# Gated linear attention layer, then windowed sink attention layer, in split fp32

A Trainium2 kernel in raw Bass, and a series of changes to it. Each change is traced through the code, then its result is given.

The activations stay in `XH` and `XL`, a high and a low part, and each weight block of 256 columns arrives in four units, which `act` and `dve` split into `WHI` and `WLO` for the matmuls on `pe`. `evac` scales each finished block, or adds a residual to it, on the way from `PS` into `stageT`, and `sp` stores it, some blocks by way of transposes into `stageN`. Between the projections, the first layer updates a decayed state per head in chunks of 64 rows, and the second runs a softmax with sinks over 128 keys. In that softmax `dve` takes maxima and sums in `st2`, `act` takes exponentials, `pool` normalises, and `pe` transposes and multiplies by the values. Each engine runs its own stream, and counting semaphores order the hand-overs between streams and within one.

## The inputs

The reference program's inputs, by name, type and shape:

~~~text
x: float32 [1, 1024, 2048]
a_norm: float32 [1, 2048]
a_w_in: float32 [1, 2048, 6160]
a_w_alpha_up: float32 [1, 16, 1024]
a_b_alpha: float32 [1, 1024]
a_out_norm: float32 [1, 512]
a_w_out: float32 [1, 2048, 2048]
kv_norm: float32 [2048]
w_kv: float32 [2048, 512]
k_norm: float32 [64]
b_norm: float32 [1, 2048]
b_w_in: float32 [1, 2048, 4096]
b_q_norm: float32 [1, 64]
b_sinks: float32 [1, 32]
b_w_out: float32 [1, 2048, 2048]
~~~

## The kernel

This version passes the check below. Parts that the changes do not touch are left out, as marked.

~~~python
import concourse.bass as bass
from concourse import mybir
from contextlib import ExitStack
F32 = mybir.dt.float32
F32R = mybir.dt.float32r
ALU = mybir.AluOpType
ACT = mybir.ActivationFunctionType
AX = mybir.AxisListType
def trunk_kernel(nc, x, a_norm, a_w_in, a_w_alpha_up, a_b_alpha, a_out_norm, a_w_out,
                 kv_norm, w_kv, k_norm, b_norm, b_w_in, b_q_norm, b_sinks, b_w_out, out):
    P = 128
    SEQ, D = x.shape[1], x.shape[2]
    KT = D // P
    ST = SEQ // P
    HALF = 512
    NH = SEQ // HALF
    UK, BC = 4, 256
    NU = KT // UK
    CT = BC // P
    CHUNK = 64
    GH, DK, DV = 4, 256, 512
    RANK = a_w_alpha_up.shape[1]
    TAU = 16.0
    HD = 64
    KVH = 4
    QCT = 4
    EPS = 1e-6
    NQ, NK_, NV_, NG_ = GH * DK // BC, GH * DK // BC, GH * DV // BC, GH * DV // BC
# ... lines 29 to 36 left out
    END = OB0 + D // BC
    def scratch(name, shape):
        return nc.dram_tensor(name, shape, F32).ap()
# ... lines 40 to 51 left out
    with ctx:
        def sb(name, shape, dt=F32):
            return ctx.enter_context(nc.sbuf_tensor(name, shape, dt))
        def sem(name):
            return ctx.enter_context(nc.semaphore(name))
        XH = sb("XH", [P, KT, SEQ], F32R)
        XL = sb("XL", [P, KT, SEQ], F32R)
        WRAW = sb("WRAW", [P, NU, UK, BC])
        WHI = sb("WHI", [P, 2, UK, BC], F32R)
        WLO = sb("WLO", [P, 2, UK, BC], F32R)
        RSTD = sb("RSTD", [P, SEQ])
        WORK = sb("WORK", [P, 10240])
# ... lines 64 to 66 left out
        NR = 3 * KT + DV // P + GH * DK // P + 2
# ... lines 68 to 81 left out
        PS = ctx.enter_context(nc.psum_tensor("PS", [P, 8, 512], F32))
# ... lines 83 to 181 left out
        NCONST = 11
        block = ctx.enter_context(nc.Block())
        def weights(w, b, u):
            return w[u * UK * P:(u + 1) * UK * P, bass.ds(b * BC, BC)].rearrange("(k p) c -> p k c", p=P)
        wa_in_w, wa_out_w, wb_in_w, wb_out_w = a_w_in[0], a_w_out[0], b_w_in[0], b_w_out[0]
        @block.sync
        def _(sp):
            def load_w(w, nb, b, first=False):
                for u in range(NU):
                    load_unit(w, nb, b, u, first)
            def load_unit(w, nb, b, u, first=False):
                if not first:
                    sp.wait_ge(w_lo, (nb - 1) * NU + u + 1)
                sp.dma_start(WRAW[:, u], weights(w, b, u)).then_inc(w_in[u], 16)
            def store_T(dst, nb, b):
                sp.wait_ge(out_ready, nb + 1)
                sp.dma_start(dst[bass.ds(b * BC, BC), :].rearrange("(i p) s -> p i s", p=P),
                             stageT).then_inc(stored, 16)
            def store_N(dst, nb, b):
                sp.wait_ge(out_ready, nb + 1)
                sp.dma_start(dst[:, bass.ds(b * BC, BC)].rearrange("(s p) c -> p s c", p=P),
                             stageN).then_inc(stored, 16)
            def store_x(i):
                t, q = i // 4, i % 4
                sp.wait_ge(x_cp, i + 1)
                sp.dma_start(xT_s[q * 4 * P:(q + 1) * 4 * P, t * P:(t + 1) * P].rearrange("(k p) s -> p k s", p=P),
                             xraw[:, i % 4]).then_inc(x_st[i % 4], 16)
# ... lines 209 to 238 left out
            for nb in range(KA0, VA0):
                load_w(wa_in_w, nb, nb)
                if nb > KA0:
                    sp.wait_ge(l_ready, 2 * (nb - KA0))
                else:
                    sp.wait_ge(al_ok, 2)
                for r in range(2):
                    sp.dma_start(wup[32 * r:32 * r + RANK, :],
                                 a_w_alpha_up[0][:, (nb - KA0) * DK:(nb - KA0 + 1) * DK]).then_inc(up_in, 16)
                if nb == KA0:
                    store_T(qa_s, nb - 1, nb - 1)
                else:
                    store_N(ka_s, nb - 1, nb - 1 - KA0)
            load_w(wa_in_w, VA0, VA0)
            store_N(ka_s, VA0 - 1, VA0 - 1 - KA0)
            with sp.Fori(VA0 + 1, GA0 + 1) as nb:
                load_w(wa_in_w, nb, nb)
# ... lines 256 to 260 left out
            store_T(ga_s, OA0 - 1, NG_ - 1)
            sp.wait_ge(stored, 16 * OA0)
            def load_head(t, h, first):
                if not first:
                    sp.wait_ge(o_pe, 8 * (t - 1) + 2 * h + 2)
                else:
                    sp.wait_ge(s_zero, 1)
                sp.dma_start(gq[:, h], qa_s[h * DK:(h + 1) * DK, bass.ds(t * P, P)]
                             .rearrange("(i p) s -> p i s", p=P)).then_inc(qkv_in[h], 16)
                sp.dma_start(gk[:, h], ka_s[bass.ds(t * P, P), h * DK:(h + 1) * DK]).then_inc(qkv_in[h], 16)
                sp.dma_start(gv[:, h], va_s[bass.ds(t * P, P), h * DV:(h + 1) * DV]).then_inc(qkv_in[h], 16)
                if not (first and h < 2):
                    sp.wait_ge(o_gt, 4 * t + h - 1)
                sp.dma_start(gg[:, h % 2], ga_s[h * DV:(h + 1) * DV, bass.ds(t * P, P)]
                             .rearrange("(i p) s -> p i s", p=P)).then_inc(gg_in[h % 2], 16)
            for h in range(GH):
                load_head(0, h, True)
            with sp.Fori(1, ST) as t:
                for h in range(GH):
                    load_head(t, h, False)
            def load_res(src, nb, b, first, work_free=None):
                if first:
                    sp.wait_ge(*work_free)
                else:
                    sp.wait_ge(acc_free, (nb + 1) * 4)
                sp.dma_start(bufA, src[bass.ds(b * BC, BC), :].rearrange("(i p) s -> p i s", p=P)
                             ).then_inc(res_in, 16)
            load_res(xT_s, OA0, 0, True, (o_lo, 4 * ST))
            with sp.Fori(OA0 + 1, KV0) as nb:
                load_w(wa_out_w, nb, nb - OA0)
                load_res(xT_s, nb, nb - OA0, False)
                store_T(x1_s, nb - 1, nb - (1 + OA0))
            sp.wait_ge(stored, 16 * (KV0 - 1))
            for pr in range(7):
                if pr > 0:
# ... lines 296 to 312 left out
            store_T(gb_s, OB0 - 1, D // BC - 1)
            sp.wait_ge(stored, 16 * OB0)
            sp.wait_ge(s_zero, 2)
            def load_att(t, h, first):
                if not first:
                    sp.wait_ge(s_gt, 8 * (t - 1) + 2 * h + 2)
                for c in range(2):
# ... lines 320 to 331 left out
                for c in range(2):
                    if first and c == 0:
                        sp.dma_start(sv_[64:128, h, c], vb_s[0:64, h * HD:(h + 1) * HD]).then_inc(att_in[h], 16)
                    else:
                        sp.dma_start(sv_[:, h, c], vb_s[bass.ds(t * P - 64 + 64 * c, P), h * HD:(h + 1) * HD]
                                     ).then_inc(att_in[h], 16)
            for h in range(KVH):
                load_att(0, h, True)
            with sp.Fori(1, ST) as t:
                for h in range(KVH):
                    load_att(t, h, False)
            load_res(x1_s, OB0, 0, True, (s_lo, 8 * ST))
            with sp.Fori(OB0 + 1, END) as nb:
                load_w(wb_out_w, nb, nb - OB0)
                load_res(x1_s, nb, nb - OB0, False)
                store_N(out2d, nb - 1, nb - (1 + OB0))
            store_N(out2d, END - 1, D // BC - 1)
            sp.wait_ge(stored, 16 * END)
        @block.gpsimd
        def _(pool):
            nc.gpsimd.memset(ident[:, :], 0.0).then_inc(zeroed, 1)
            nc.gpsimd.memset(ones[:, :], 1.0).then_inc(zeroed, 1)
            nc.gpsimd.memset(pair[:, :], 1.0).then_inc(zeroed, 1)
            nc.gpsimd.memset(eps_t[:, :], EPS).then_inc(zeroed, 1)
            pool.wait_ge(zeroed, 4)
            nc.gpsimd.affine_select(out=ident[:, :], in_=ident[:, :], compare_op=ALU.not_equal, fill=1.0, base=0,
                                    pattern=[[-1, P]], channel_multiplier=1).then_inc(zeroed, 1)
            nc.gpsimd.affine_select(out=pair[:, 64:128], in_=pair[:, 64:128], compare_op=ALU.is_ge, fill=0.0,
                                    base=-64, pattern=[[0, 64]], channel_multiplier=1).then_inc(zeroed, 1)
            nc.gpsimd.affine_select(out=pair[:, 0:64], in_=pair[:, 0:64], compare_op=ALU.is_ge, fill=0.0,
                                    base=63, pattern=[[0, 64]], channel_multiplier=-1).then_inc(zeroed, 1)
            for i in range(4 * ST):
                t, q = i // 4, i % 4
                pool.wait_ge(x_cp, i + 1)
                dst = (slice(None), slice(4 * q, 4 * q + 4), slice(t * P, (t + 1) * P))
                nc.gpsimd.tensor_tensor(XL[dst], xraw[:, i % 4], XH[dst].bitcast(F32), ALU.subtract
                                        ).then_inc(x_lo, 1)
            pool.wait_ge(o_lo, 4 * ST)
            nc.gpsimd.memset(sqsum, 0.0).then_inc(sum_ok, 1)
            with pool.Fori(OA0, KV0) as nb:
                for i in range(CT):
                    if i == 0:
                        pool.wait_ge(sq_done, nb - OA0 + 1)
                    pool.wait_ge(sum_ok, (nb - OA0) * 2 + i + 1)
                    nc.gpsimd.tensor_tensor(sqsum, sqsum, bufB[:, i], ALU.add).then_inc(sum_ok, 1)
            def normalise(n, i):
                e = ex_[:, i % 2, 0:512].rearrange("p (g k) -> p g k", g=4)
                pool.wait_ge(s_sm, 3 * n + 3)
                if not isinstance(n, int) or n >= 2:
                    pool.wait_ge(s_tr, n - 1)
                nc.gpsimd.tensor_tensor(pr_[:, i % 2], e,
                                        st2[:, 8 + 4 * (i % 2):12 + 4 * (i % 2)].unsqueeze(2).to_broadcast([P, 4, P]),
                                        ALU.mult).then_inc(s_pr, 1)
            for i in range(8):
                normalise(i, i)
            with pool.Fori(1, ST) as t:
                for i in range(8):
                    normalise(8 * t + i, i)
        @block.scalar
        def _(act):
            def split_hi(nb, u, gain):
                act.wait_ge(w_in[u], 16 * (nb + 1))
                if isinstance(nb, int) and nb == 0 and u < 2:
                    pass
                elif u == 1:
                    act.wait_ge(acc_ready, 4 * nb)
                elif u >= 2:
                    act.wait_ge(unit_used, 3 * nb + u - 1)
                else:
                    act.wait_ge(unit_used, 3 * nb)
                if gain is None:
                    nc.scalar.copy(WHI[:, u % 2], WRAW[:, u]).then_inc(w_hi, 1)
                    return
                for k in range(UK):
                    g = gain[:, (u * UK + k) % gain.shape[1]:(u * UK + k) % gain.shape[1] + 1]
                    last = nc.scalar.activation(WHI[:, u % 2, k], WRAW[:, u, k], ACT.Copy, scale=g)
                last.then_inc(w_hi, 1)
            def splits(nb, gain, *us):
                for u in us:
                    split_hi(nb, u, gain)
            def copy_T(nb, tb):
                for g in range(4):
                    act.wait_ge(t_ready, 4 * tb + g + 1)
                    last = nc.scalar.copy(stageN[:, 2 * g:2 * g + 2, :],
                                          PS[:, 4 + g, :].rearrange("p (s c) -> p s c", s=2))
                    if g < 3:
                        last.then_inc(t_free, 1)
                last.then_inc(out_ready, 1)
            def square(nb, k):
                act.wait_ge(acc_free, 4 * nb + 8)
                nc.scalar.activation(bufB, stageT, ACT.Square).then_inc(sq_done, 1)
            def roots(nb, k):
                for j in range(4):
                    act.wait_ge(n_ready, 4 * k + j + 1)
                    last = nc.scalar.activation(bufA[:, j // 2, (j % 2) * HALF:(j % 2 + 1) * HALF], PS[:, 4 + j, :],
                                                ACT.Sqrt, scale=1.0 / HD, bias=eps_t[:, 0:1])
                last.then_inc(n_root, 1)
            def silu(nb, k):
                act.wait_ge(acc_free, 4 * nb + 8)
                nc.scalar.activation(stageT, stageT, ACT.Silu).then_inc(out_ready, 1)
            act.wait_ge(zeroed, 7)
            for t in range(ST):
                for q in range(4):
                    i = 4 * t + q
                    act.wait_ge(x_tr, i + 1)
                    nc.scalar.copy(XH[:, 4 * q:4 * q + 4, t * P:(t + 1) * P],
                                   PS[:, 4 + i % 4, :].rearrange("p (k s) -> p k s", k=4)).then_inc(x_hi, 1)
                nc.scalar.activation(xin[:, t % 4], xin[:, t % 4], ACT.Square,
                                     accum_out=ssq[:, t:t + 1]).then_inc(x_sq, 1)
                if t == 0:
                    act.wait_ge(wa_sc, 2)
                    nc.scalar.copy(WHI[:, :, :, :].rearrange("p a k (b c) -> p (a k b) c", c=P)[:, :, 0:RANK],
                                   wa[:, :, :]).then_inc(wa_hi, 1)
            act.wait_ge(ss_pe, 1)
            for j in range(NH):
                nc.scalar.activation(RSTD[:, j * HALF:(j + 1) * HALF], PS[:, j, :], ACT.Sqrt,
                                     scale=1.0 / D, bias=eps_t[:, 0:1]).then_inc(ms_rt, 1)
            act.wait_ge(al_pe, 1)
            splits(0, g_a, 0)
            splits(0, g_a, 1, 2, 3)
            splits(1, g_a, 0)
            with act.Fori(1, KA0) as nb:
                splits(nb, g_a, 1, 2, 3)
                splits(nb + 1, g_a, 0)
            for nb in range(KA0, VA0):
                h = nb - KA0
                splits(nb, g_a, 1)
                if h > 0:
                    copy_T(nb - 1, h - 1)
                splits(nb, g_a, 2, 3)
                for i in range(2):
                    n = 2 * h + i
                    e = bufA[:, 1]
                    act.wait_ge(l_abs, n + 1)
                    nc.scalar.activation(e, e, ACT.Exp).then_inc(l_log, 1)
                    act.wait_ge(l_log, 3 * n + 1)
                    nc.scalar.activation(e, e, ACT.Ln, bias=ones[:, 0:1]).then_inc(l_log, 1)
                    act.wait_ge(l_cum, n + 1)
                    nc.scalar.activation(bufB[:, i], bufB[:, i], ACT.Exp, scale=1.0 / TAU).then_inc(l_exp, 1)
                    nc.scalar.activation(dc[:, n, :], bufA[:, 1].rearrange("p (c s) -> p c s", s=CHUNK)[:, :, CHUNK - 1],
                                         ACT.Exp, scale=1.0 / TAU).then_inc(l_log, 1)
                splits(nb + 1, g_a, 0)
            splits(VA0, g_a, 1)
# ... lines 475 to 477 left out
            with act.Fori(VA0 + 1, GA0) as nb:
                splits(nb, g_a, 1)
                copy_T(nb - 1, nb - (1 + KA0))
                splits(nb, g_a, 2, 3)
                splits(nb + 1, g_a, 0)
            splits(GA0, g_a, 1)
            copy_T(GA0 - 1, GA0 - 1 - KA0)
            splits(GA0, g_a, 2, 3)
            splits(GA0 + 1, g_a, 0)
# ... lines 487 to 494 left out
            def gla_out(t, h):
                n = 4 * t + h
                act.wait_ge(o_pe, 8 * t + 2 * h + 2)
                if not isinstance(n, int) or n >= 1:
                    act.wait_ge(o_tr, n)
                nc.scalar.activation(onrm, PS[:, 4 + h % 2, :], ACT.Square,
                                     accum_out=st1[:, h:h + 1]).then_inc(o_ss, 1)
                act.wait_ge(o_ss, n + 1)
                nc.scalar.activation(st1[:, h:h + 1], st1[:, h:h + 1], ACT.Sqrt, scale=1.0 / DV,
                                     bias=eps_t[:, 0:1]).then_inc(o_rt, 1)
                act.wait_ge(o_rc, n + 1)
                nc.scalar.activation(onrm, PS[:, 4 + h % 2, :], ACT.Copy,
                                     scale=st1[:, 4 + h:5 + h]).then_inc(o_nm, 1)
            def gla_hi(t, h):
                n = 4 * t + h
                act.wait_ge(o_gt, n + 1)
                nc.scalar.copy(XH[:, 4 * h:4 * h + 4, bass.ds(t * P, P)],
                               ogate.rearrange("p (i s) -> p i s", i=4)).then_inc(o_hi, 1)
            def gla_act(t):
                for h in range(GH):
                    gla_out(t, h)
                    gla_hi(t, h)
# ... lines 517 to 527 left out
            def pair_hi(pr, src, unit):
                if unit is not None:
                    act.wait_ge(unit_used, 3 * nb + unit + 1)
                act.wait_ge(rel_in, 16 * (pr + 1)) if pr < 7 else None
                nc.scalar.copy(XH[:, 2 * pr:2 * pr + 2, :], src).then_inc(r_hi, 1)
# ... lines 533 to 549 left out
            for j in range(NH):
                nc.scalar.activation(RSTD[:, j * HALF:(j + 1) * HALF], PS[:, 4 + j, :], ACT.Sqrt,
                                     scale=1.0 / D, bias=eps_t[:, 0:1]).then_inc(ms_rt, 1)
            splits(KV0, g_kv, 3)
            splits(KV0 + 1, g_kv, 0)
# ... lines 555 to 582 left out
            def att_act(t, first):
                for s in range(10):
                    if s < 8:
                        n = 8 * t + s
                        lo = 64 if first and s % 2 == 0 else 0
                        act.wait_ge(s_sub, n + 1)
                        if lo:
                            e4 = ex_[:, s % 2, 0:512].rearrange("p (g k) -> p g k", g=4)[:, :, lo:]
# ... lines 591 to 595 left out
                    if 1 <= s <= 8:
                        i = s - 1
                        n = 8 * t + i
                        act.wait_ge(s_tr, n + 1)
                        if not (first and i < 2):
                            act.wait_ge(s_pv, n - 1)
                        nc.scalar.copy(pt_[:, i % 2], PS[:, 4 + i % 2, :].rearrange("p (r k) -> p r k", r=2)
                                       ).then_inc(s_cp, 1)
                    if s >= 2:
# ... lines 605 to 608 left out
                        nc.scalar.copy(XH[:, 4 * h:4 * h + 4, bass.ds(t * P + CHUNK * c, CHUNK)],
                                       so_[:, i % 2]).then_inc(s_hi, 1)
            att_act(0, True)
            with act.Fori(1, ST) as t:
                att_act(t, False)
# ... lines 614 to 620 left out
            splits(END - 1, None, 1)
            copy_T(END - 2, END - 2 - OB0 + NK_ + NV_ + 1)
            splits(END - 1, None, 2, 3)
            copy_T(END - 1, END - 1 - OB0 + NK_ + NV_ + 1)
        @block.vector
        def _(dve):
            def split_lo(nb, u, gain):
                dve.wait_ge(w_hi, NU * nb + u + 1)
                hi = WHI[:, u % 2].bitcast(F32)
                if gain is None:
                    nc.vector.tensor_tensor(WLO[:, u % 2], WRAW[:, u], hi, ALU.subtract).then_inc(w_lo, 1)
                    return
                for k in range(UK):
                    g = gain[:, (u * UK + k) % gain.shape[1]:(u * UK + k) % gain.shape[1] + 1]
                    last = nc.vector.scalar_tensor_tensor(WLO[:, u % 2, k], WRAW[:, u, k], g, hi[:, k],
                                                          ALU.mult, ALU.subtract)
                last.then_inc(w_lo, 1)
            def splits(nb, gain, *us):
                for u in us:
                    split_lo(nb, u, gain)
            def evac(nb, scale=None, factor=None, add=None, final=False):
                if not (isinstance(nb, int) and nb == 0):
                    dve.wait_ge(stored, 16 * nb)
                for j in range(4):
                    ct, cols = j // NH, slice((j % NH) * HALF, (j % NH + 1) * HALF)
                    dve.wait_ge(acc_ready, 4 * nb + j + 1)
                    dst, src = stageT[:, ct, cols], PS[:, j, :]
                    if add is not None:
                        i = nc.vector.tensor_tensor(dst, src, add[:, ct, cols], ALU.add)
                    elif factor is not None:
                        i = nc.vector.tensor_tensor(dst, src, factor[:, ct, cols], ALU.mult)
                    elif scale is not None:
                        i = nc.vector.scalar_tensor_tensor(dst, src, scale, RSTD[:, cols], ALU.mult, ALU.mult)
                    else:
                        i = nc.vector.tensor_tensor(dst, src, RSTD[:, cols], ALU.mult)
                    i.then_inc(acc_free, 1)
                if final:
                    dve.wait_ge(acc_free, 4 * nb + 8)
                    nc.vector.tensor_copy(st1[:, 0:1], eps_t[:, 0:1]).then_inc(out_ready, 1)
            def head_norm(k, gain):
                dve.wait_ge(n_root, k + 1)
                nc.vector.reciprocal(bufA, bufA).then_inc(n_dve, 1)
                dve.wait_ge(n_dve, k + 1)
                for i in range(CT):
                    last = nc.vector.scalar_tensor_tensor(stageT[:, i], stageT[:, i], gain, bufA[:, i],
                                                          ALU.mult, ALU.mult)
                last.then_inc(out_ready, 1)
# ... lines 668 to 687 left out
                nc.vector.tensor_copy(xraw[:, i % 4].rearrange("p k s -> p (k s)"), PS[:, 4 + i % 4, :]
                                      ).then_inc(x_cp, 1)
                if i == 4:
                    dve.wait_ge(wa_hi, 1)
                    nc.vector.tensor_tensor(wcat[:, :, 32:32 + RANK], wa[:, :, :],
                                            wcat[:, :, 0:RANK].bitcast(F32), ALU.subtract).then_inc(wa_lo, 1)
            for j in range(NH):
                dve.wait_ge(ms_rt, j + 1)
                nc.vector.reciprocal(RSTD[:, j * HALF:(j + 1) * HALF], RSTD[:, j * HALF:(j + 1) * HALF]
                                     ).then_inc(rstd_ok, 1)
            dve.wait_ge(rstd_ok, NH)
            dve.wait_ge(al_pe, 1)
            for s in range(4):
                dve.wait_ge(x_st[s], 16 * ST)
            dve.wait_ge(x_lo, 4 * ST)
            nc.vector.memset(wup, 0.0).then_inc(al_ok, 1)
            for j in range(NH):
                last = nc.vector.tensor_tensor(alow[:, j * HALF:(j + 1) * HALF], PS[0:64, 4 + j, :],
                                               RSTD[0:64, j * HALF:(j + 1) * HALF], ALU.mult)
            last.then_inc(al_ok, 1)
            splits(0, g_a, 0)
            splits(0, g_a, 1, 2, 3)
            splits(1, g_a, 0)
            evac(0, scale=DK ** -0.5, final=True)
            with dve.Fori(1, KA0) as nb:
                splits(nb, g_a, 1, 2, 3)
                splits(nb + 1, g_a, 0)
                evac(nb, scale=DK ** -0.5, final=True)
            for nb in range(KA0, VA0):
                splits(nb, g_a, 1, 2, 3)
                for i in range(2):
                    n = 2 * (nb - KA0) + i
                    z, e = bufA[:, 0], bufA[:, 1]
                    dve.wait_ge(l_ready, n + 1)
                    if n > 0:
                        dve.wait_ge(l_log, 3 * n)
                    for j in range(NH):
                        last = nc.vector.tensor_scalar(z[:, j * HALF:(j + 1) * HALF], PS[:, 4 + 2 * i + j, :],
                                                       b_al[:, n:n + 1], None, ALU.add)
                    last.then_inc(l_dve, 1)
                    dve.wait_ge(l_dve, 3 * n + 1)
                    nc.vector.scalar_tensor_tensor(e, z, -1.0, z, ALU.mult, ALU.min).then_inc(l_abs, 1)
                    dve.wait_ge(l_log, 3 * n + 2)
                    nc.vector.scalar_tensor_tensor(z, z, 0.0, e, ALU.min, ALU.subtract).then_inc(l_dve, 1)
                    dve.wait_ge(l_dve, 3 * n + 2)
                    for c in range(SEQ // CHUNK):
# ... lines 734 to 744 left out
                splits(nb + 1, g_a, 0)
                dve.wait_ge(l_ok, 2 * (nb - KA0) + 2)
                evac(nb, factor=bufB)
            with dve.Fori(VA0, GA0) as nb:
                splits(nb, g_a, 1, 2, 3)
                splits(nb + 1, g_a, 0)
                evac(nb)
            with dve.Fori(GA0, OA0 - 1) as nb:
                splits(nb, g_a, 1, 2, 3)
                splits(nb + 1, g_a, 0)
                evac(nb)
            splits(OA0 - 1, g_a, 1, 2, 3)
            splits(OA0, g_o, 0)
            evac(OA0 - 1)
            dve.wait_ge(stored, 16 * OA0)
            nc.vector.memset(WORK[:, 0:4096], 0.0).then_inc(s_zero, 1)
            dve.wait_ge(s_zero, 1)
            def gla_update(t, i):
                h, c = i // 2, i % 2
                n = 8 * t + i
                dve.wait_ge(kv_pe, n + 1)
                if not isinstance(n, int) or n >= 1:
                    dve.wait_ge(o_pe, n)
                    dve.wait_ge(st_up, n)
                for k in range(2):
                    last = nc.vector.scalar_tensor_tensor(state[:, h, k], state[:, h, k],
                                                          dc[:, 2 * h + k, bass.ds(2 * t + c, 1)],
                                                          PS[:, 2 * (i % 2) + k, :], ALU.mult, ALU.add)
                last.then_inc(st_up, 1)
            def gla_recip(t, h):
                dve.wait_ge(o_rt, 4 * t + h + 1)
                nc.vector.reciprocal(st1[:, 4 + h:5 + h], st1[:, h:h + 1]).then_inc(o_rc, 1)
            def gla_gate(t, h):
                n = 4 * t + h
                dve.wait_ge(o_tr, n + 1)
                dve.wait_ge(gg_in[h % 2], 16 * (2 * t + h // 2 + 1))
                if not isinstance(n, int) or n >= 1:
                    dve.wait_ge(o_lo, n)
                nc.vector.tensor_tensor(ogate, PS[:, 6 + h % 2, :], gg[:, h % 2].rearrange("p i s -> p (i s)"),
                                        ALU.mult).then_inc(o_gt, 1)
            def gla_lo(t, h):
                n = 4 * t + h
                dve.wait_ge(o_hi, n + 1)
                dst = (slice(None), slice(4 * h, 4 * h + 4), bass.ds(t * P, P))
                nc.vector.tensor_tensor(XL[dst], ogate.rearrange("p (i s) -> p i s", i=4), XH[dst].bitcast(F32),
                                        ALU.subtract).then_inc(o_lo, 1)
# ... lines 791 to 805 left out
            with dve.Fori(1, ST) as t:
                gla_dve(t)
            def evac_res(nb, k, final=False):
                dve.wait_ge(res_in, 16 * (k + 1))
                evac(nb, add=bufA, final=final)
            with dve.Fori(OA0, KV0 - 1) as nb:
                splits(nb, g_o, 1, 2, 3)
                splits(nb + 1, g_o, 0)
                evac_res(nb, nb - OA0)
            def pair_lo(pr, src):
                dve.wait_ge(r_hi, pr + 1)
                dst = (slice(None), slice(2 * pr, 2 * pr + 2), slice(None))
                nc.vector.tensor_tensor(XL[dst], src, XH[dst].bitcast(F32), ALU.subtract).then_inc(r_lo, 1)
# ... lines 819 to 837 left out
            splits(KV0 + 1, g_kv, 0)
            evac(KV0)
            splits(KV0 + 1, g_kv, 1)
            head_norm(0, kgain[:, 0:1])
            splits(KV0 + 1, g_kv, 2, 3)
            splits(QB0, g_b, 0)
            evac(KV0 + 1)
            splits(QB0, g_b, 1, 2, 3)
            splits(QB0 + 1, g_b, 0)
            evac(QB0)
            with dve.Fori(QB0 + 1, GB0) as nb:
                splits(nb, g_b, 1)
                head_norm(nb - QB0, ones[:, 0:1])
                splits(nb, g_b, 2, 3)
                splits(nb + 1, g_b, 0)
                evac(nb)
            splits(GB0, g_b, 1)
            head_norm(GB0 - QB0, ones[:, 0:1])
            splits(GB0, g_b, 2, 3)
            splits(GB0 + 1, g_b, 0)
            evac(GB0)
            with dve.Fori(GB0 + 1, OB0 - 1) as nb:
                splits(nb, g_b, 1, 2, 3)
                splits(nb + 1, g_b, 0)
                evac(nb)
            splits(OB0 - 1, g_b, 1, 2, 3)
            splits(OB0, None, 0)
            evac(OB0 - 1)
            dve.wait_ge(stored, 16 * OB0)
            nc.vector.memset(WORK[:, 4096:9216], 0.0).then_inc(s_zero, 1)
            dve.wait_ge(s_zero, 2)
            def scores(i):
                return PS[:, 2 * (i % 2):2 * (i % 2) + 2, 0:256].rearrange("p a (j k) -> p a j k", j=2)
            def att_front(t, i, first):
                n = 8 * t + i
                lo = 64 if first and i % 2 == 0 else 0
                mx = st2[:, 0:4]
                sk = sinks[:, i // 2, :]
                dve.wait_ge(s_pe, n + 1)
                if not (first and i == 0):
                    dve.wait_ge(s_sub, n)
                nc.vector.tensor_reduce(mx.rearrange("p (a j) -> p a j", a=2), scores(i)[:, :, :, lo:], AX.X, ALU.max
                                        ).then_inc(s_mx0, 1)
                dve.wait_ge(s_mx0, 2 * n + 1)
                nc.vector.tensor_tensor(mx, mx, sk, ALU.max).then_inc(s_mx0, 1)
                dve.wait_ge(s_mx0, 2 * n + 2)
                if not (first and i < 2):
                    dve.wait_ge(s_pr, n - 1)
                nc.vector.tensor_tensor(ex_[:, i % 2, 512:516], sk, mx, ALU.subtract)
                nc.vector.tensor_tensor(
                    ex_[:, i % 2, 0:512].rearrange("p (a j k) -> p a j k", a=2, j=2)[:, :, :, lo:],
                    scores(i)[:, :, :, lo:],
                    mx.rearrange("p (a j) -> p a j", a=2).unsqueeze(3).to_broadcast([P, 2, 2, P - lo]),
                    ALU.subtract).then_inc(s_sub, 1)
            def att_back(t, i, first):
                n = 8 * t + i
                sm, rc = st2[:, 4:8], st2[:, 8 + 4 * (i % 2):12 + 4 * (i % 2)]
                dve.wait_ge(s_exp, n + 1)
                if not (first and i == 0):
                    dve.wait_ge(s_sm, 3 * n)
                if not (first and i < 2):
                    dve.wait_ge(s_pr, n - 1)
                nc.vector.tensor_reduce(sm, ex_[:, i % 2, 0:512].rearrange("p (g k) -> p g k", g=4), AX.X, ALU.add
                                        ).then_inc(s_sm, 1)
                dve.wait_ge(s_sm, 3 * n + 1)
                nc.vector.tensor_tensor(sm, sm, ex_[:, i % 2, 512:516], ALU.add).then_inc(s_sm, 1)
                dve.wait_ge(s_sm, 3 * n + 2)
                nc.vector.reciprocal(rc, sm).then_inc(s_sm, 1)
            def att_gate(t, i, first):
                n = 8 * t + i
                h, c = i // 2, i % 2
                dve.wait_ge(s_pv, n + 1)
                if not (first and i < 2):
                    dve.wait_ge(s_lo, n - 1)
                nc.vector.tensor_tensor(so_[:, i % 2], PS[:, 6 + i % 2, 0:256].rearrange("p (i s) -> p i s", i=QCT),
                                        sg_[:, h, :, CHUNK * c:CHUNK * (c + 1)], ALU.mult).then_inc(s_gt, 1)
            def att_lo(t, i):
                n = 8 * t + i
                h, c = i // 2, i % 2
                dve.wait_ge(s_hi, n + 1)
                dst = (slice(None), slice(4 * h, 4 * h + 4), bass.ds(t * P + CHUNK * c, CHUNK))
                nc.vector.tensor_tensor(XL[dst], so_[:, i % 2], XH[dst].bitcast(F32), ALU.subtract
                                        ).then_inc(s_lo, 1)
            def att_dve(t, first):
                for s in range(11):
                    if s < 8:
                        att_front(t, s, first)
                    if 1 <= s <= 8:
                        att_back(t, s - 1, first)
                    if 2 <= s <= 9:
                        att_gate(t, s - 2, first)
                    if s >= 3:
                        att_lo(t, s - 3)
                    if first and s in (6, 7):
                        pass
            att_dve(0, True)
            with dve.Fori(1, ST) as t:
                att_dve(t, False)
# ... lines 936 to 942 left out
        def _(pe):
            def unit(nb, u, ready=None):
                pe.wait_ge(w_lo, NU * nb + u + 1)
                if ready is not None:
                    pe.wait_ge(*ready)
                for j in range(4):
# ... lines 949 to 961 left out
            def units(nb, *us):
                for u in us:
                    unit(nb, u)
            def transposes(nb, tb):
                pe.wait_ge(acc_free, 4 * nb + 8)
                for g in range(4):
                    for s in range(2):
                        for ct in range(CT):
                            st = 2 * g + s
                            last = nc.tensor.transpose(PS[:, 4 + g, (2 * s + ct) * P:(2 * s + ct + 1) * P],
                                                       stageT[:, ct, st * P:(st + 1) * P], ident[:, :])
                    last.then_inc(t_ready, 1)
            def head_sums(k, sq_count):
                pe.wait_ge(sq_done, sq_count)
                for j in range(4):
                    nc.tensor.matmul(PS[:, 4 + j, :], pair[:, :],
                                     bufB[:, j // NH, (j % NH) * HALF:(j % NH + 1) * HALF],
                                     start=True, stop=True).then_inc(n_ready, 1)
            pe.wait_ge(zeroed, 7)
            pe.wait_ge(consts_in, 16 * NCONST)
            nc.tensor.transpose(PS[:, 0, 0:NR], vrows[:, :], ident[0:NR, 0:NR]).then_inc(v_pe, 1)
            nc.tensor.matmul(PS[:, 1, 0:KVH * 8], ones[0:1, :], srow[:, :], start=True, stop=True).then_inc(v_pe, 1)
            for i in range(4 * ST):
                t, q = i // 4, i % 4
# ... lines 986 to 993 left out
            for t in range(ST):
                pe.wait_ge(x_sq, t + 1)
                last = nc.tensor.matmul(PS[:, t // 4, (t % 4) * P:(t % 4 + 1) * P],
                                        ssq[:, t:t + 1].to_broadcast([P, P]), ident[:, :], start=True, stop=True)
            last.then_inc(ss_pe, 1)
            pe.wait_ge(x_cp, 4 * ST)
# ... lines 1000 to 1009 left out
            pe.wait_ge(ms_rt, NH)
            with pe.Fori(0, KA0) as nb:
                units(nb, 0, 1, 2, 3)
            for nb in range(KA0, VA0):
                h = nb - KA0
                units(nb, 0)
                if h > 0:
# ... lines 1017 to 1022 left out
                for i in range(2):
                    for j in range(NH):
                        last = nc.tensor.matmul(PS[:, 4 + 2 * i + j, :], wup[:, i * P:(i + 1) * P],
                                                alow[:, j * HALF:(j + 1) * HALF], start=True, stop=True)
                    last.then_inc(l_ready, 1)
                units(nb, 2, 3)
# ... lines 1029 to 1031 left out
            with pe.Fori(VA0 + 1, GA0 + 1) as nb:
                units(nb, 0)
                transposes(nb - 1, nb - (1 + KA0))
                units(nb, 1, 2, 3)
            with pe.Fori(GA0 + 1, OA0) as nb:
                units(nb, 0, 1, 2, 3)
            def gla_kv(t, i):
                h, c = i // 2, i % 2
                rows = slice(c * CHUNK, (c + 1) * CHUNK)
                n = 8 * t + i
                pe.wait_ge(qkv_in[h], 48 * (t + 1))
                if not isinstance(n, int) or n >= 2:
                    pe.wait_ge(st_up, n - 1)
                for k in range(2):
                    last = nc.tensor.matmul(PS[:, 2 * (i % 2) + k, :], gk[rows, h, k * P:(k + 1) * P],
                                            gv[rows, h, :], start=True, stop=True)
                last.then_inc(kv_pe, 1)
            def gla_o(t, i):
                h, c = i // 2, i % 2
                rows = slice(c * CHUNK, (c + 1) * CHUNK)
                n = 8 * t + i
                pe.wait_ge(st_up, n + 1)
                if not isinstance(n, int) or n >= 4:
                    pe.wait_ge(o_nm, 4 * t + h - 1)
                for k in range(2):
                    last = nc.tensor.matmul(PS[rows, 4 + h % 2, :], gq[:, h, k, rows], state[:, h, k],
                                            start=k == 0, stop=k == 1)
                last.then_inc(o_pe, 1)
            def gla_tr(t, h):
                n = 4 * t + h
                pe.wait_ge(o_nm, n + 1)
                if not isinstance(n, int) or n >= 2:
                    pe.wait_ge(o_gt, n - 1)
                for k in range(4):
                    last = nc.tensor.transpose(PS[:, 6 + h % 2, k * P:(k + 1) * P], onrm[:, k * P:(k + 1) * P],
                                               ident[:, :])
                last.then_inc(o_tr, 1)
            def gla_pe(t):
                gla_kv(t, 0)
                for i in range(8):
                    if i < 7:
                        gla_kv(t, i + 1)
                    gla_o(t, i)
                    if i % 2 == 0 and i > 0:
                        gla_tr(t, i // 2 - 1)
                gla_tr(t, GH - 1)
# ... lines 1078 to 1104 left out
            def att_scores(t, i, first):
# ... lines 1106 to 1110 left out
                if not (first and i < 2):
                    pe.wait_ge(s_sub, n - 1)
                for a in range(2):
                    rows = slice(a * HD, (a + 1) * HD)
# ... lines 1115 to 1119 left out
            def att_tr(t, i, first):
                n = 8 * t + i
                pe.wait_ge(s_pr, n + 1)
                if not (first and i < 2):
                    pe.wait_ge(s_cp, n - 1)
                for g in range(4):
                    last = nc.tensor.transpose(PS[:, 4 + i % 2, g * P:(g + 1) * P], pr_[:, i % 2, g, :], ident[:, :])
                last.then_inc(s_tr, 1)
            def att_pv(t, i, first):
                n = 8 * t + i
                h, c = i // 2, i % 2
                pe.wait_ge(s_cp, n + 1)
                if not (first and i < 2):
                    pe.wait_ge(s_gt, n - 1)
                for a in range(2):
                    last = nc.tensor.matmul(PS[a * HD:(a + 1) * HD, 6 + i % 2, 0:256], sv_[:, h, c, :],
                                            pt_[:, i % 2, a, :], start=True, stop=True)
                last.then_inc(s_pv, 1)
            def att_pe(t, first):
                for s in range(10):
                    if s < 8:
                        att_scores(t, s, first)
                    if 1 <= s <= 8:
                        att_tr(t, s - 1, first)
                    if s >= 2:
                        att_pv(t, s - 2, first)
# ... lines 1146 to 1156 left out
_INS = ['x', 'a_norm', 'a_w_in', 'a_w_alpha_up', 'a_b_alpha', 'a_out_norm', 'a_w_out', 'kv_norm', 'w_kv', 'k_norm',
        'b_norm', 'b_w_in', 'b_q_norm', 'b_sinks', 'b_w_out']
def kernel(**inputs):
# ... lines 1160 to 1165 left out
    for name in _INS:
        a = _np.ascontiguousarray(inputs[name])
        arrays[f"in_{name}_dram"] = a
        args.append(nc.dram_tensor(f"in_{name}_dram", a.shape, _mybir.dt.from_np(a.dtype), kind="ExternalInput").ap())
    shape = _np.asarray(inputs['x']).shape
    args.append(nc.dram_tensor("out_0_dram", shape, _mybir.dt.float32, kind="ExternalOutput").ap())
# ... lines 1172 to 1175 left out
~~~

## The check

Each version is built for the chip and then run in the instruction-level simulator with its race detector on. The run must end, and the outputs must be finite and agree with the reference within bounds. A version can fail by a data race (a PSUM bank conflict among them), a semaphore race, a deadlock, NaN or inf, wrong values, a read of memory that it has not written, or a refusal by the build. The simulator fills memory that was never written with NaN and refuses most reads of bytes that still belong to an earlier tile.

## Change 1, to the kernel above

~~~diff
--- before.py
+++ after.py
@@ -391,9 +391,7 @@
         def _(act):
             def split_hi(nb, u, gain):
                 act.wait_ge(w_in[u], 16 * (nb + 1))
-                if isinstance(nb, int) and nb == 0 and u < 2:
-                    pass
-                elif u == 1:
+                if u == 1:
                     act.wait_ge(acc_ready, 4 * nb)
                 elif u >= 2:
                     act.wait_ge(unit_used, 3 * nb + u - 1)
@@ -448,9 +446,7 @@
                                      scale=1.0 / D, bias=eps_t[:, 0:1]).then_inc(ms_rt, 1)
             act.wait_ge(al_pe, 1)
             splits(0, g_a, 0)
-            splits(0, g_a, 1, 2, 3)
-            splits(1, g_a, 0)
-            with act.Fori(1, KA0) as nb:
+            with act.Fori(0, KA0) as nb:
                 splits(nb, g_a, 1, 2, 3)
                 splits(nb + 1, g_a, 0)
             for nb in range(KA0, VA0):
@@ -639,8 +635,7 @@
                 for u in us:
                     split_lo(nb, u, gain)
             def evac(nb, scale=None, factor=None, add=None, final=False):
-                if not (isinstance(nb, int) and nb == 0):
-                    dve.wait_ge(stored, 16 * nb)
+                dve.wait_ge(stored, 16 * nb)
                 for j in range(4):
                     ct, cols = j // NH, slice((j % NH) * HALF, (j % NH + 1) * HALF)
                     dve.wait_ge(acc_ready, 4 * nb + j + 1)
@@ -706,10 +701,7 @@
                                                RSTD[0:64, j * HALF:(j + 1) * HALF], ALU.mult)
             last.then_inc(al_ok, 1)
             splits(0, g_a, 0)
-            splits(0, g_a, 1, 2, 3)
-            splits(1, g_a, 0)
-            evac(0, scale=DK ** -0.5, final=True)
-            with dve.Fori(1, KA0) as nb:
+            with dve.Fori(0, KA0) as nb:
                 splits(nb, g_a, 1, 2, 3)
                 splits(nb + 1, g_a, 0)
                 evac(nb, scale=DK ** -0.5, final=True)
@@ -874,8 +866,6 @@
                 mx = st2[:, 0:4]
                 sk = sinks[:, i // 2, :]
                 dve.wait_ge(s_pe, n + 1)
-                if not (first and i == 0):
-                    dve.wait_ge(s_sub, n)
                 nc.vector.tensor_reduce(mx.rearrange("p (a j) -> p a j", a=2), scores(i)[:, :, :, lo:], AX.X, ALU.max
                                         ).then_inc(s_mx0, 1)
                 dve.wait_ge(s_mx0, 2 * n + 1)
@@ -893,10 +883,6 @@
                 n = 8 * t + i
                 sm, rc = st2[:, 4:8], st2[:, 8 + 4 * (i % 2):12 + 4 * (i % 2)]
                 dve.wait_ge(s_exp, n + 1)
-                if not (first and i == 0):
-                    dve.wait_ge(s_sm, 3 * n)
-                if not (first and i < 2):
-                    dve.wait_ge(s_pr, n - 1)
                 nc.vector.tensor_reduce(sm, ex_[:, i % 2, 0:512].rearrange("p (g k) -> p g k", g=4), AX.X, ALU.add
                                         ).then_inc(s_sm, 1)
                 dve.wait_ge(s_sm, 3 * n + 1)
~~~

The change folds block 0 into the `act` and `dve` loops, drops the block-0 branches of `split_hi` and `evac`, and removes waits on `s_sub`, `s_sm` and `s_pr` in `att_front` and `att_back`. Two things are to be checked: whether every `split_hi` and `evac` wait at block 0 can be met, and whether `st2` is overwritten in the attention only after its earlier readers have finished.

The literal `splits(0, g_a, 0)` now asks `unit_used` for 3 * 0 = 0. In trip 0 of `act.Fori(0, KA0)` unit 1 asks `acc_ready` for 0, and units 2 and 3 ask `unit_used` for 1 and 2, numbers that the dropped `u < 2` branch never touched. `evac` asks `stored` for 0. Every block-0 wait can be met.

In the attention `mx` is `st2[:, 0:4]` for every `i`. Step 0 of `att_dve(0, True)` runs only `att_front` for `i` = 0: its last wait is `s_mx0` >= 2, which covers the max, and then two subtractions read `mx`. Step 1 opens with `att_front` for `i` = 1, which waits for `s_pe` >= 2 and writes `mx` by `tensor_reduce`. The printed `s_sub` wait of `att_scores` is skipped for `first and i < 2`.

The Trainium skill (VectorE: DVE Perf Modes) states that the drain between Vector operations is no data-visibility fence. The write of `st2` is unordered against the subtraction `sk, mx`: a data race.

Verdict: it fails with a data race.

Result: the version failed with a data race.

~~~text
RaceCondition: Single-core race (core 0)
WRITE(st2) without proper synchronization with prior op READ(st2) which is DVE instruction #1491, but this WRITE is only synchronized with DVE instructions through #1490.
Prior Instruction I-3883 : DVE TensorTensor wait:S[s_mx0]>=2 out=[dt.float32@WORK_set+5888:[[10240, 128], [1, 4]]] in=[dt.float32@sinks_set:[[16, 128], [1, 4]], dt.float32@st2_set:[[16, 128], [1, 4]]] op=AluOpType.subtract 
Current Instruction I-3886 : DVE TensorReduce wait:S[s_pe]>=2 out=[dt.float32@st2_set:[[16, 128], [1, 4]]] in=[dt.float32@PS_set+1024:[[4096, 128], [512, 2], [128, 2], [1, 128]]] op=AluOpType.max axis=AxisListType.X  update:S[s_mx0]++1
~~~

## Change 2, to the kernel above

~~~diff
--- before.py
+++ after.py
@@ -893,10 +893,6 @@
                 n = 8 * t + i
                 sm, rc = st2[:, 4:8], st2[:, 8 + 4 * (i % 2):12 + 4 * (i % 2)]
                 dve.wait_ge(s_exp, n + 1)
-                if not (first and i == 0):
-                    dve.wait_ge(s_sm, 3 * n)
-                if not (first and i < 2):
-                    dve.wait_ge(s_pr, n - 1)
                 nc.vector.tensor_reduce(sm, ex_[:, i % 2, 0:512].rearrange("p (g k) -> p g k", g=4), AX.X, ALU.add
                                         ).then_inc(s_sm, 1)
                 dve.wait_ge(s_sm, 3 * n + 1)
~~~

The change removes from `att_back` its waits on `s_sm` and `s_pr`, so that only `s_exp` stands before the sum into `sm`. Two things are to be checked: whether the previous `reciprocal` has finished reading `sm` before the next `tensor_reduce` writes it, at every `i`, and whether `normalise` has finished with a half of `rc` before `att_back` writes that half again.

`reciprocal(rc, sm)` takes `s_sm` to 3 * n + 3, and `normalise` of that n starts only at that count. In step s of `att_dve`, `att_front` for s precedes `att_back` for s - 1. So ahead of `att_back` at `i` = 1 to 6 stands `att_front` at `i` + 1, whose `s_pr` wait asks for 8t + i: the previous `normalise` has ended, hence the previous `reciprocal`. At `i` = 0 with t >= 1, `att_front` at 1 asks for 8t likewise; at t = 0 it has no predecessor.

At `i` = 7, `att_gate` for 5 stands between, waiting for `s_pv` of `att_pv` 5. On `pe` step 7 puts `att_tr` for 6, which waits for `normalise` 6, ahead of that `att_pv`, and the Trainium skill (TensorE: Matmul & The Clock Gate) has matmuls complete in program order. `sm` is free at every `i`.

`rc` alternates by `i % 2`. `att_front` of the same n keeps `dve.wait_ge(s_pr, n - 1)`, which counts `normalise` n - 2, the half's last reader. The first two writes have no earlier reader.

Verdict: it passes the check.

Result: the version passed the check.

## Change 3, on top of change 2

~~~diff
--- before.py
+++ after.py
@@ -448,9 +448,7 @@
                                      scale=1.0 / D, bias=eps_t[:, 0:1]).then_inc(ms_rt, 1)
             act.wait_ge(al_pe, 1)
             splits(0, g_a, 0)
-            splits(0, g_a, 1, 2, 3)
-            splits(1, g_a, 0)
-            with act.Fori(1, KA0) as nb:
+            with act.Fori(0, KA0) as nb:
                 splits(nb, g_a, 1, 2, 3)
                 splits(nb + 1, g_a, 0)
             for nb in range(KA0, VA0):
@@ -639,8 +637,7 @@
                 for u in us:
                     split_lo(nb, u, gain)
             def evac(nb, scale=None, factor=None, add=None, final=False):
-                if not (isinstance(nb, int) and nb == 0):
-                    dve.wait_ge(stored, 16 * nb)
+                dve.wait_ge(stored, 16 * nb)
                 for j in range(4):
                     ct, cols = j // NH, slice((j % NH) * HALF, (j % NH + 1) * HALF)
                     dve.wait_ge(acc_ready, 4 * nb + j + 1)
@@ -706,10 +703,7 @@
                                                RSTD[0:64, j * HALF:(j + 1) * HALF], ALU.mult)
             last.then_inc(al_ok, 1)
             splits(0, g_a, 0)
-            splits(0, g_a, 1, 2, 3)
-            splits(1, g_a, 0)
-            evac(0, scale=DK ** -0.5, final=True)
-            with dve.Fori(1, KA0) as nb:
+            with dve.Fori(0, KA0) as nb:
                 splits(nb, g_a, 1, 2, 3)
                 splits(nb + 1, g_a, 0)
                 evac(nb, scale=DK ** -0.5, final=True)
@@ -874,8 +868,6 @@
                 mx = st2[:, 0:4]
                 sk = sinks[:, i // 2, :]
                 dve.wait_ge(s_pe, n + 1)
-                if not (first and i == 0):
-                    dve.wait_ge(s_sub, n)
                 nc.vector.tensor_reduce(mx.rearrange("p (a j) -> p a j", a=2), scores(i)[:, :, :, lo:], AX.X, ALU.max
                                         ).then_inc(s_mx0, 1)
                 dve.wait_ge(s_mx0, 2 * n + 1)
~~~

The change starts the first `act` and `dve` weight loops at block 0, makes `evac` always wait on `stored`, and removes the `s_sub` wait from `att_front`. Two things are to be checked: whether the previous subtractions have finished reading `mx` before the next `tensor_reduce` overwrites it, and whether the rolled loops keep block 0's order of splits and `evac` with waits that can be met.

`mx` is `st2[:, 0:4]` whatever `i` is. For `i` = 0 of `att_dve(0, True)`, `att_front` waits for `s_mx0` >= 2, so the max is finished, and then issues two subtractions that read `mx`; the second raises `s_sub`. Step 0 holds nothing else on `dve`. Step 1 starts with `att_front` for `i` = 1, which waits for `s_pe` >= 2 and then writes `mx` by `tensor_reduce`. The `s_sub` wait printed in `att_scores` is skipped for `first and i < 2`, and afterwards asks for n - 1, one short of the n needed. The reads and the write are ordered by their place in the queue alone, which is not completion. `st2` is overwritten with no ordering against the subtraction `sk, mx`: a data race.

The rolled loops hold. Trip 0 runs units 1, 2, 3, then unit 0 of block 1, then `evac` on `dve`, the peeled order. It asks `acc_ready` for 0, `unit_used` for 1, 2 and 3, and `stored` for 0. These waits can be met, so they do not keep the program from the attention.

Verdict: it fails with a data race.

Result: the version failed with a data race.

~~~text
RaceCondition: Single-core race (core 0)
WRITE(st2) without proper synchronization with prior op READ(st2) which is DVE instruction #1491, but this WRITE is only synchronized with DVE instructions through #1490.
Prior Instruction I-3882 : DVE TensorTensor wait:S[s_mx0]>=2 out=[dt.float32@WORK_set+5888:[[10240, 128], [1, 4]]] in=[dt.float32@sinks_set:[[16, 128], [1, 4]], dt.float32@st2_set:[[16, 128], [1, 4]]] op=AluOpType.subtract 
Current Instruction I-3885 : DVE TensorReduce wait:S[s_pe]>=2 out=[dt.float32@st2_set:[[16, 128], [1, 4]]] in=[dt.float32@PS_set+1024:[[4096, 128], [512, 2], [128, 2], [1, 128]]] op=AluOpType.max axis=AxisListType.X  update:S[s_mx0]++1
~~~

## Change 4, to the kernel above

~~~diff
--- before.py
+++ after.py
@@ -448,9 +448,7 @@
                                      scale=1.0 / D, bias=eps_t[:, 0:1]).then_inc(ms_rt, 1)
             act.wait_ge(al_pe, 1)
             splits(0, g_a, 0)
-            splits(0, g_a, 1, 2, 3)
-            splits(1, g_a, 0)
-            with act.Fori(1, KA0) as nb:
+            with act.Fori(0, KA0) as nb:
                 splits(nb, g_a, 1, 2, 3)
                 splits(nb + 1, g_a, 0)
             for nb in range(KA0, VA0):
~~~

The change removes the peeled block 0 from the `act` stream and starts its first `Fori` at 0, while the `dve` stream keeps its peeled copy. Two things are to be checked: whether `split_hi`, given a loop register equal to 0, waits for thresholds that can be met at that point, and whether `w_hi` and `w_lo` still pair the same units on `act` and `dve`.

`splits(0, g_a, 0)` stays a literal call and takes the `pass` branch. In trip 0 of `act.Fori(0, KA0)` `nb` is a loop register, so `isinstance(nb, int)` is false: unit 1 asks `acc_ready` for 4 * 0 = 0, met at once. Units 2 and 3 ask `unit_used` for 1 and 2, and `splits(nb + 1, g_a, 0)` asks for 3, the numbers the literal calls computed. On `pe` units 0, 1 and 2 wait for `w_lo` of 1, 2 and 3, fed from splits that precede those waits on `act`. The peeled `dve` code runs `split_lo` on all four units ahead of `evac(0, scale=DK ** -0.5, final=True)`, so nothing there holds them back.

`split_hi` raises `w_hi` once per unit. The order on `act` is unit 0, then per trip units 1, 2, 3 and the next block's 0, so unit u of block nb is increment 4 * nb + u + 1. That is the `NU * nb + u + 1` for which `split_lo` waits. Both streams leave their loops after `splits(KA0, g_a, 0)` in effect and go on with unit 1 of block KA0. The pairs match.

Verdict: it passes the check.

Result: the version passed the check.

## Change 5, on top of change 4

~~~diff
--- before.py
+++ after.py
@@ -391,9 +391,7 @@
         def _(act):
             def split_hi(nb, u, gain):
                 act.wait_ge(w_in[u], 16 * (nb + 1))
-                if isinstance(nb, int) and nb == 0 and u < 2:
-                    pass
-                elif u == 1:
+                if u == 1:
                     act.wait_ge(acc_ready, 4 * nb)
                 elif u >= 2:
                     act.wait_ge(unit_used, 3 * nb + u - 1)
@@ -637,8 +635,7 @@
                 for u in us:
                     split_lo(nb, u, gain)
             def evac(nb, scale=None, factor=None, add=None, final=False):
-                if not (isinstance(nb, int) and nb == 0):
-                    dve.wait_ge(stored, 16 * nb)
+                dve.wait_ge(stored, 16 * nb)
                 for j in range(4):
                     ct, cols = j // NH, slice((j % NH) * HALF, (j % NH + 1) * HALF)
                     dve.wait_ge(acc_ready, 4 * nb + j + 1)
@@ -891,10 +888,6 @@
                 n = 8 * t + i
                 sm, rc = st2[:, 4:8], st2[:, 8 + 4 * (i % 2):12 + 4 * (i % 2)]
                 dve.wait_ge(s_exp, n + 1)
-                if not (first and i == 0):
-                    dve.wait_ge(s_sm, 3 * n)
-                if not (first and i < 2):
-                    dve.wait_ge(s_pr, n - 1)
                 nc.vector.tensor_reduce(sm, ex_[:, i % 2, 0:512].rearrange("p (g k) -> p g k", g=4), AX.X, ALU.add
                                         ).then_inc(s_sm, 1)
                 dve.wait_ge(s_sm, 3 * n + 1)
~~~

The change drops the literal block-0 branches of `split_hi` and `evac`, and removes the `s_sm` and `s_pr` waits from `att_back`. Two things are to be checked: whether `sm` and each half of `rc` in `st2` are rewritten only after `reciprocal` and `normalise` have read them, and whether the block-0 waits on `unit_used`, `acc_ready` and `stored` can be met when they are reached.

`sm` is `st2[:, 4:8]`, last read by `reciprocal`, which brings `s_sm` to 3 * n + 3, the count at which `normalise` of n starts. For `i` up to 6, `att_front` at `i` + 1 runs ahead of `att_back` at `i` and asks `s_pr` for 8t + i; so `normalise` of the preceding n is over and its `reciprocal` too. The first `att_back` of all has no predecessor. For `i` = 7, `att_gate` 5 waits on `att_pv` 5, which `pe` issues after `att_tr` 6 has waited for `normalise` 6; matmuls complete in program order (the Trainium skill, TensorE: Matmul & The Clock Gate). For `rc`, `att_front` of the same n asks `s_pr` for n - 1 from n = 2 on, so `normalise` n - 2 has left that half; the first two writes have no earlier reader.

At block 0, unit 0 asks `unit_used` for 0, unit 1 asks `acc_ready` for 0, and `evac(0, scale=DK ** -0.5, final=True)` asks `stored` for 0; counters start there. Units 2 and 3 ask `unit_used` for 1 and 2, numbers outside the dropped branch, after `act` has issued units 0 and 1. Every wait can be met.

Verdict: it passes the check.

Result: the version passed the check.
